# A change to a kernel

A Trainium2 kernel in Tile. Each change is traced through the code before it is run; then its result is given, and at the end why.

## The inputs

From the reference program:

~~~python
D_MODEL = 1024
BATCH = 1
SEQ = 1024
DEPTH = 2
EPS = 1e-6
ROPE_THETA = 10000.0
MASK_VALUE = -1e30
DN_HEADS = 4
DN_DK = 128
DN_DV = 128
DN_CONV = 4
DN_CHUNK = 64
SC_CHANNELS = 512
SC_CONV = 3
HG_HEADS = 4
HG_DK = 128
HG_DV = 128
HG_CHUNK = 64
SWA_PATTERNS = ((128, 1), (512, 4), (2048, 16))
SWA_HEADS = 4
SWA_DH = 128
FFN_HIDDEN = -(-8 * D_MODEL // (3 * 256)) * 256
DN_W = DN_HEADS * DN_DK
DN_VW = DN_HEADS * DN_DV
AB_SPLITS = (2 * DN_W + DN_VW, DN_VW, DN_HEADS, DN_HEADS, SC_CHANNELS, SC_CHANNELS, SC_CHANNELS)
AB_IN = sum(AB_SPLITS)
AB_OUT = DN_VW + SC_CHANNELS
HG_W = HG_HEADS * HG_DK
HG_VW = HG_HEADS * HG_DV
SWA_W = len(SWA_PATTERNS) * SWA_HEADS * SWA_DH
CD_SPLITS = (HG_W, HG_W, HG_VW, HG_VW, SWA_W, SWA_W, SWA_W)
CD_IN = sum(CD_SPLITS)
CD_OUT = HG_VW + SWA_HEADS * SWA_DH
N_EVEN = (DEPTH + 1) // 2
N_ODD = DEPTH // 2
kernel_name = 'hybrid_deltanet_shortconv_hgrn2_dilated_swa'
_drawn_inputs = setup_inputs
def setup_inputs(seed: int = 0) -> dict:
    key = jax.random.key(seed)
    keys = iter(jax.random.split(key, 24))
    f32 = jnp.float32
    def dense(shape, fan_in):
        return jax.random.normal(next(keys), shape, f32) * (fan_in ** -0.5)
    def gain(shape):
        return 1.0 + 0.02 * jax.random.normal(next(keys), shape, f32)
    x = jax.random.normal(next(keys), (BATCH, SEQ, D_MODEL), f32)
    norm_mix_g = gain((DEPTH, D_MODEL))
    norm_ffn_g = gain((DEPTH, D_MODEL))
    norm_final_g = gain((D_MODEL,))
    ab_w_in = dense((N_EVEN, D_MODEL, AB_IN), D_MODEL)
    dn_conv_w = dense((N_EVEN, DN_CONV, 2 * DN_W + DN_VW), DN_CONV)
    dn_a_log = jnp.log(jax.random.uniform(next(keys), (N_EVEN, DN_HEADS), f32, 1.0, 16.0))
    dt = jnp.exp(jax.random.uniform(next(keys), (N_EVEN, DN_HEADS), f32, math.log(1e-3), math.log(1e-1)))
    dn_dt_bias = dt + jnp.log(-jnp.expm1(-dt))
    dn_norm_g = gain((N_EVEN, DN_DV))
    sc_conv_w = dense((N_EVEN, SC_CONV, SC_CHANNELS), SC_CONV)
    ab_w_out = dense((N_EVEN, AB_OUT, D_MODEL), AB_OUT)
    cd_w_in = dense((N_ODD, D_MODEL, CD_IN), D_MODEL)
    hg_lower_bounds = 0.1 * jax.random.normal(next(keys), (N_ODD, HG_W), f32)
    hg_norm_g = gain((N_ODD, HG_DV))
    cd_w_out = dense((N_ODD, CD_OUT, D_MODEL), CD_OUT)
    ffn_w_gate = dense((DEPTH, D_MODEL, FFN_HIDDEN), D_MODEL)
    ffn_w_up = dense((DEPTH, D_MODEL, FFN_HIDDEN), D_MODEL)
    ffn_w_down = dense((DEPTH, FFN_HIDDEN, D_MODEL), FFN_HIDDEN)
    return {'x': x, 'norm_mix_g': norm_mix_g, 'norm_ffn_g': norm_ffn_g, 'norm_final_g': norm_final_g,
            'ab_w_in': ab_w_in, 'dn_conv_w': dn_conv_w, 'dn_a_log': dn_a_log, 'dn_dt_bias': dn_dt_bias,
            'dn_norm_g': dn_norm_g, 'sc_conv_w': sc_conv_w, 'ab_w_out': ab_w_out,
            'cd_w_in': cd_w_in, 'hg_lower_bounds': hg_lower_bounds, 'hg_norm_g': hg_norm_g,
            'cd_w_out': cd_w_out, 'ffn_w_gate': ffn_w_gate, 'ffn_w_up': ffn_w_up, 'ffn_w_down': ffn_w_down}
def setup_inputs(seed=0):
    import zlib
    import numpy as np
    out = dict(_drawn_inputs(seed))
    spreads = {}
    factors = {'norm_ffn_g': 3.262, 'norm_final_g': 2.998, 'dn_norm_g': 7.178, 'hg_norm_g': 8.0}
    for name, (base, spread) in spreads.items():
        noise = np.random.default_rng([zlib.crc32(name.encode()), seed]).standard_normal(out[name].shape)
        drawn = base * np.exp(spread * noise) if base else spread * noise
        out[name] = jnp.asarray(drawn.astype(out[name].dtype))
    for name, factor in factors.items():
        out[name] = (out[name] * factor).astype(out[name].dtype)
    return out
~~~

## The kernel

This version passes the check below. Parts that the changes do not touch are left out, as marked.

~~~python
from contextlib import ExitStack
import numpy as np
import concourse.bass as bass
import concourse.tile as tile
from concourse import mybir
from concourse._compat import with_exitstack
F32 = mybir.dt.float32
F32R = mybir.dt.float32r
I32 = mybir.dt.int32
AF = mybir.ActivationFunctionType
ALU = mybir.AluOpType
PSUM = bass.MemoryType.PSUM
# ... lines 13 to 17 left out
KT = DM // P
NH = 2
HT = 512
# ... lines 21 to 24 left out
KH = KT // 2
# ... lines 26 to 29 left out
R_MIX, R_FFN, R_FIN, R_CONV, R_SC, R_DNG, R_HGG, R_LB, R_ADT, R_END = 0, 16, 32, 40, 88, 100, 101, 102, 106, 114
# ... lines 31 to 41 left out
def hybrid_trunk_kernel(ctx: ExitStack, tc: tile.TileContext, x_t, w_all, w_down, w_ba, vecs, c_f, c_i, c_rope, out):
    nc = tc.nc
    V, S, G, T = nc.vector, nc.scalar, nc.gpsimd, nc.tensor
# ... lines 45 to 53 left out
    ring = ctx.enter_context(pool("ring", side="right"))
# ... lines 55 to 80 left out
        return ring.tile([P, 2, DM], F32R, tag="w", name="w", bufs=4)
# ... lines 82 to 85 left out
            raw = ring.tile([P, DM], F32, tag="raw", name="raw", bufs=2)
# ... lines 87 to 106 left out
    def hk(hn, z, k):
        return hn[k // KH][z][:, k % KH, :]
    def proj(w, hn, order=range(KT), o=None, first=True, last=True, late=False):
# ... lines 110 to 112 left out
    def quarter(pool_=None, name="hn"):
        p, n = (hnp, 8) if pool_ is None else (pool_, 6)
        return tuple(p.tile([P, KH, HT], F32R, tag="hn", name=name + "hl"[z], bufs=n) for z in range(2))
    hd = [[dr.tile([P, KT, HT], F32, name=f"hd{j}{i}") for i in range(NH)] for j in range(3)]
    cat = [[dr.tile([KT, P, HT], F32, name=f"cat{i}{j}") for j in range(NH)] for i in range(2)]
    class Trunk:
# ... lines 119 to 126 left out
        def begin(self, half, src, ds=range(KT)):
            self.h[half] = [self.hp.tile([P, KH, HT], F32, tag=f"h{half}{i}", name=f"h{half}{i}", bufs=1)
# ... lines 129 to 133 left out
        def at(self, half, d):
            return self.h[half][d // KH][:, d % KH, :]
# ... lines 136 to 150 left out
        def sums(self, half, cols=ALL, ahead=0):
# ... lines 152 to 187 left out
        def spread(self, r):
            n = r.shape[1]
            pb = psm()[:, 0:n * P]
            for j in range(n):
                T.transpose(pb[:, j * P:(j + 1) * P], r[:, j:j + 1].to_broadcast([P, P]), ident)
            return pb
        def save(self, half, d, dst):
            dma(dst[:, d, :], self.at(half, d))
        def scale(self, half, row, pb, ks=range(KT)):
            for k in ks:
                h = self.at(half, k)
                V.scalar_tensor_tensor(h, h, vec[:, row + k:row + k + 1], pb, op0=MULT, op1=MULT)
        def norm(self, half, row, dg=None):
            pb = self.spread(self.rms(half) if dg is None else dg)
            hn = [quarter(), quarter()]
            for k in range(KT):
                self.scale(half, row, pb, (k,))
# ... lines 205 to 209 left out
    def norm_first(tr, row, dg):
        pb = tr.spread(dg)
        b11, b21 = quarter(), quarter()
        for i, q in enumerate((b11, b21)):
            for k in (0, 2):
                tr.scale(0, row, pb, range(i * KH + k, i * KH + k + 2))
                splits(q, tr.h[0][i], ((k, k + 2),))
        return b11, b21
    class Up:
        def __init__(self, layer, left):
# ... lines 220 to 225 left out
            self.x, self.y, self.z, self.u2, self.g1, self.c22 = {}, {}, {}, {}, {}, {}
# ... lines 227 to 230 left out
        def raw(self, kind, f, spare=False):
            t = self.left.tile([P, DM], F32, tag="spare", name="raw", bufs=1) if spare else \
                ring.tile([P, DM], F32, tag="raw", name="raw", bufs=2)
            dma(t, self.source(kind, f))
            return t
# ... lines 236 to 248 left out
        def named(self, f, u, left, right):
            v = u.rearrange("p z (k c) -> p z k c", k=KT)
            for i, n in enumerate((left, right)):
                if n:
                    self.units[f][n] = tuple(v[:, z, i * KH:(i + 1) * KH] for z in range(2))
# ... lines 254 to 269 left out
        def prod(self, o, f, name, b, first=True, last=True, ks=range(KH), late=False):
# ... lines 271 to 298 left out
        def p6(self, f, t2):
            self.prod(self.x[f], f, "s2", t2, first=False)
            s = self.u2[f] = self.kept(f < 3, "u2")
# ... lines 302 to 317 left out
        def end12(self, f, b22):
# ... lines 319 to 322 left out
            V.tensor_tensor(h, self.u2.pop(f), z, op=ADD)
# ... lines 324 to 370 left out
        def run(self, tr, row, b11, b21, hx, close, left, right):
            E = mybir.EngineType
            with tc.manual_schedule(engines={E.PE, E.DVE, E.Activation, E.Pool}):
                b22, t3, t4 = self.turn(tr, row, b11, b21, hx, close, left, right)
# ... lines 375 to 426 left out
        def last_pair(self, b11, b21, b22, t1, t2, t3, t4, hx):
# ... lines 428 to 430 left out
                return self.left.tile([P, DM], F32, tag="spare", name="raw", bufs=1)
# ... lines 432 to 434 left out
                return ring.tile([P, DM], F32, tag="raw", name="raw", bufs=2)
# ... lines 436 to 439 left out
            def operand(p=None):
                raw, n = raws.pop(0)
                q = (p or hnp).tile([P, KH, HT], F32R, tag="hn", name="hidq", bufs=6 if p else 8)
# ... lines 443 to 496 left out
        def turn(self, tr, row, b11, b21, hx, close, left, right):
            def sub(eng, dst, x, y):
                eng.tensor_tensor(dst, x, y, op=SUB)
            xa = hx.tile([P, 2, DM], F32, tag="hn", name="xa", bufs=6)
            xu = hx.tile([P, 2, DM], F32R, tag="hn", name="xu", bufs=6)
            for i, kind in enumerate("gu"):
                dma(xa[:, i, :], self.source(kind, 1))
            ga, sa = xa[:, 0, :], xa[:, 1, :]
            w2 = self.raw("g", 2, True)
            u0, g0 = (ring.tile([P, DM], F32, tag="raw", name="raw", bufs=2) for _ in range(2))
            dma(g0, self.source("g", 0))
            dma(u0, self.source("u", 0))
            V.tensor_tensor(sa[:, HT:], sa[:, :HT], sa[:, HT:], op=ADD)
            sub(V, sa[:, :HT], sa[:, HT:], ga[:, :HT])
            split(xu[:, 0, :], xu[:, 1, :], sa)
            self.named(1, xu, "s2", "s1")
            self.part_a(0, g0)
            self.part_a(1, ga)
            self.part_a(2, w2)
            s = self.sums(g0, u0)
            sub(G, u0[:, :HT], g0[:, :HT], u0[:, :HT])
            sub(G, g0[:, HT:], g0[:, HT:], s[:, :HT])
            low = self.prepared(0, s, "s2", "s1")
            self.p1(0, b11)
            low()
# ... lines 522 to 526 left out
            pb = tr.spread(dg)
# ... lines 528 to 533 left out
            (a0, b0), (a1, b1) = tr.h[0], tr.h[1]
# ... lines 535 to 538 left out
            def comb(t, dst, x, y, between=lambda: None):
                for c in (lo, hi):
                    sub(V, dst[:, c, :], x[:, c, :], y[:, c, :])
# ... lines 542 to 547 left out
            def rest(t, src):
                for c in (lo, hi):
                    sub(V, t[1][:, c, :], src[:, c, :], t[0][:, c, :].bitcast(F32))
            tr.scale(1, row, pb, (0,))
            g = [self.snap(0)]
            low = self.prepared(0, u0, "s3", "a22")
            s = self.left.tile([P, DM], F32, tag="s", name="ws", bufs=1)
            sub(G, s[:, HT:], ga[:, HT:], sa[:, :HT])
            tr.scale(1, row, pb, (1, 2, 3))
            comb(t1, a0, a1, a0)
            low()
            u1 = self.raw("u", 1)
            tr.scale(1, row, pb, range(KH, KT))
            low = self.prepared(0, g0, None, "s4")
            low()
            u2 = self.raw("u", 2)
            sub(G, u1[:, :HT], ga[:, :HT], u1[:, :HT])
            rest(t1, a0)
# ... lines 566 to 568 left out
            comb(t2, a0, b1, a0)
            rest(t2, a0)
# ... lines 571 to 573 left out
            V.tensor_tensor(sa[:, HT:], u2[:, :HT], u2[:, HT:], op=ADD)
            sub(V, sa[:, :HT], sa[:, HT:], w2[:, :HT])
            low = self.prepared(2, sa, "s2", "s1")
            sub(G, w2[:, HT:], w2[:, HT:], sa[:, :HT])
            sub(G, u2[:, :HT], w2[:, :HT], u2[:, :HT])
            self.p6(0, t2)
            comb(t3, a1, b1, a1, low)
            self.p6(1, t2)
            rest(t3, a1)
            self.p5(2, t1, psg())
            low = self.prepared(1, u1, "s3", "a22")
            self.p6(2, t2)
            comb(t4, b0, b0, a0, low)
            rest(t4, b0)
            rest(b22, b1)
# ... lines 589 to 602 left out
            low = self.prepared(1, s, None, "s4", us[0])
            low()
            low = self.prepared(2, u2, "s3", "a22", us[1])
            low()
            self.add11(2, g[2])
            self.part(2, w2, None, "s4")
            a, b = self.raw("g", 3), self.raw("u", 3)
            low = self.prepared(3, a, "a11", "a12")
            self.end(0, t4, b22)
            low()
# ... lines 613 to 617 left out
    class Local(Up):
        def __init__(self, left):
# ... lines 620 to 622 left out
            self.b12 = dr.tile([P, KH, HT], F32, name="b12")
            self.units = {f: {} for f in range(len(PAIRS) + 1)}
            self.x, self.y, self.z, self.u2, self.g1, self.c22 = {}, {}, {}, {}, {}, {}
# ... lines 626 to 648 left out
        def silu2(self, f, half, d, x):
            th = self.right.tile([P, HT], F32, tag="sw", name="th", bufs=2)
            S.activation(th, x, AF.Tanh, scale=0.5)
# ... lines 652 to 665 left out
        def decay(self, f, step):
# ... lines 667 to 679 left out
            elif step == 2:
                S.activation(x, x, AF.Exp, scale=-1.0)
            elif step == 3:
                y, c = self.scratch("dy"), self.right.tile([P, HT], F32, tag="c", name="c", bufs=2)
                self.decays[u] += [y, c]
                S.activation(c, x, AF.Ln, scale=self.lb[:, h:h + 1], bias=1.0)
                S.activation(y, x, AF.Ln, scale=1.0, bias=1.0)
            else:
# ... lines 688 to 690 left out
                elif step == 5:
                    S.activation(y, y, AF.Exp, scale=-1.0)
# ... lines 693 to 759 left out
        def add12(self, f):
            h, z = self.u2.pop(f), self.z[f]
# ... lines 762 to 771 left out
        def run(self, tr, row, b11, b21, hx, close, left, right):
# ... lines 773 to 775 left out
            with tc.manual_schedule(engines=engines):
                b22, t3, t4 = self.turn(tr, row, b11, b21, hx, close, left, right)
# ... lines 778 to 798 left out
            n = f + 1
            self.p1(f, b11, True)
            self.copy22(f - 1)
            self.decay(f - 1, 2)
            self.decay(f - 1, 3)
            if not last:
                an = self.raw("g", n, n % 3 == 1)
            else:
                raws = [self.left.tile([P, DM], F32, tag="spare", name="raw", bufs=1),
                        ring.tile([P, DM], F32, tag="raw", name="raw", bufs=2)]
                for raw, j in zip(raws, (8, 9)):
                    dma(raw, w_all[W_AT["cd", j]])
            self.add22(f - 1)
            self.decay(f - 1, 4)
            self.part_b(f, self.s)
            self.sums_late(self.a, self.b, self.s)
            self.p2(f, b21, psm())
            g = self.snap(f)
            self.rope22(f - 1)
            self.decay(f - 1, 5)
            self.decay(f, 0)
            self.end21(f - 1, t4)
            self.add11(f)
            self.part_c(f, self.b)
            self.rope11(f)
            self.decay(f, 1)
            self.end12(f - 1, b22)
            self.p6(f, t2)
            self.rope21(f - 1)
            self.part_d(f, self.a)
            self.decay(f - 1, 6)
            if not last:
                bn = self.raw("u", n, n % 3 == 2)
            self.add12(f - 1)
            if not last:
                self.part_a(n, an)
            self.decay(f - 1, 7)
            self.store()
            self.p5(f, t1, psg())
            if last:
                self.lead_w = [unit(), unit()]
                split(self.lead_w[0][:, 0, :], self.lead_w[0][:, 1, :], raws[0])
                self.lead_raw = raws[1]
            self.rope12(f - 1)
            if not last:
                self.s = self.sums(an, bn)
                self.a, self.b = an, bn
            else:
                self.back = [ring.tile([P, DM], F32, tag="raw", name="raw", bufs=2) for _ in range(2)]
                for i, raw in enumerate(self.back):
                    dma(raw.rearrange("p (k t) -> p k t", k=2), self.b12[:, 2 * i:2 * i + 2, :])
            if f == 3:
                self.bounds()
            self.store()
            self.p7(f, t3)
        def early(self, hx):
            def sub(eng, dst, x, y):
                eng.tensor_tensor(dst, x, y, op=SUB)
            xa = hx.tile([P, 2, DM], F32, tag="hn", name="xa", bufs=6)
            xu = hx.tile([P, 2, DM], F32R, tag="hn", name="xu", bufs=6)
            u0, g0 = (ring.tile([P, DM], F32, tag="raw", name="raw", bufs=2) for _ in range(2))
            dma(g0, self.source("g", 0))
            for i, kind in enumerate("gu"):
                dma(xa[:, i, :], self.source(kind, 1))
            dma(u0, self.source("u", 0))
            w2 = self.raw("g", 2, True)
            ga, sa = xa[:, 0, :], xa[:, 1, :]
            self.part_a(0, g0)
            low1 = self.prepared(1, ga, "a11", "a12")
            V.tensor_tensor(sa[:, HT:], sa[:, :HT], sa[:, HT:], op=ADD)
            sub(V, sa[:, :HT], sa[:, HT:], ga[:, :HT])
            split(xu[:, 0, :], xu[:, 1, :], sa)
            self.named(1, xu, "s2", "s1")
            low2 = self.prepared(2, w2, "a11", "a12")
            s = self.sums(g0, u0)
            sub(G, u0[:, :HT], g0[:, :HT], u0[:, :HT])
            sub(G, g0[:, HT:], g0[:, HT:], s[:, :HT])
            low = self.prepared(0, s, "s2", "s1")
            self.begun = ga, sa, w2, u0, g0, (low1, low, low2)
        def turn(self, tr, row, b11, b21, hx, close, left, right):
# ... lines 879 to 894 stand in the diff
            self.p2(2, b21, psm())
            tr.short.close()
            self.snaps = left("snaps")
            (a0, b0), (a1, b1) = tr.h[0], tr.h[1]
            lo, hi = slice(0, 2), slice(2, 4)
            t1, b22 = quarter(name="t1"), quarter(name="b22")
            t2, t3, t4 = quarter(hx, "t2"), quarter(hx, "t3"), quarter(hx, "t4")
            self.t12 = t1, t2
            def comb(t, dst, x, y, between=lambda: None):
                for c in (lo, hi):
                    sub(V, dst[:, c, :], x[:, c, :], y[:, c, :])
                    high(t, dst, (c,))
                    if c is lo:
                        between()
            def high(t, src, cs=(lo, hi)):
                for c in cs:
                    S.copy(t[0][:, c, :], src[:, c, :])
            def rest(t, src):
                for c in (lo, hi):
                    sub(V, t[1][:, c, :], src[:, c, :], t[0][:, c, :].bitcast(F32))
            g = [self.snap(0)]
# ... lines 916 to 937 stand in the diff
            high(b22, b1)
# ... lines 939 to 949 stand in the diff
            self.p6(2, t2)
            comb(t4, b0, b0, a0, low)
            rest(t4, b0)
            rest(b22, b1)
            close()
            self.right = right("local")
            us = self.take()
            self.right.tile([P, 8], F32, name="pad")
            self.lb, self.omlb = (self.right.tile([P, 4], F32, name=n) for n in ("lb", "omlb"))
            self.lbe = self.right.tile([P, 8], F32, name="lbe")
            self.rmask = self.right.tile([P, HT], F32, name="rmask")
            self.table = self.right.tile([P, 2, T_LEN], F32, name="rope")
            dma(self.table, c_rope)
            dma(self.rmask, c_f[:, C_RM:C_END])
            self.p7(0, t3)
            self.copy22(0)
            self.add22(0)
# ... lines 967 to 972 stand in the diff
            self.add11(2)
            a = self.raw("g", 3)
            self.end21(0, t4)
            self.rope21(0)
            self.part(2, u2, "s3", "a22")
            b = self.raw("u", 3)
            self.end12(0, b22)
            self.add12(0)
            self.part(2, w2, None, "s4")
            self.end21(1, t4)
            self.rope21(1)
            self.part(3, a, "a11", "a12")
            self.end12(1, b22)
            self.add12(1)
            self.s = self.sums(a, b)
            while self.stores or self.adds:
                self.flush()
            self.p7(2, t3)
            self.a, self.b = a, b
            return b22, t3, t4
    def down(layer, up, tr, hx, hr, src, step, after):
        NK = NF // 2
        places = iter("hhxxxx" "hhhhxx" "hhxxxx" "hhhhxx" "hhxxxx" "xxhhhh")
        x = [up.bank, psm(), psm(), psm()]
        z = [psg(), psg(), psu(), psu()]
        def weights(src, n):
            w = unit()
            raw = ring.tile([P, DM], F32, tag="raw", name="raw", bufs=2)
            dma(raw[:, 0:n], src)
            split(w[:, 0, 0:n], w[:, 1, 0:n], raw[:, 0:n])
            return w
        def operand(src, i):
            n = min(2, NK - 2 * i)
            p, b = (hx, 6) if next(places) == "x" else (hnp, 8)
            q = p.tile([P, KH, HT], F32R, tag="hn", name="hidq", bufs=b)
            raw = hr.tile([P, 2, HT], F32, tag="hr", name="hr", bufs=2)
            dma(raw[:, 0:n], src[2 * i:2 * i + n].rearrange("f p t -> p f t"))
            split(q[:, 0:n, :], q[:, 2:2 + n, :], raw[:, 0:n])
            return q
        def add(half, d, o, cols=ALL, done=True):
            h = tr.at(half, d)[:, cols]
            with tc.high_priority(offset=100):
                V.tensor_tensor(h, h, o[:, cols], op=ADD)
            if done:
                after(half, d, cols)
        def last(part, d):
            a, b = slice(0, HT // 2), slice(HT // 2, HT)
            with tc.manual_schedule(engines={mybir.EngineType.PE, mybir.EngineType.DVE}):
                oa, ob = psu(), psm()
                part(oa, range(NK), a)
                add(1, d, oa, a)
                part(ob, range(3), b)
                parts = tr.sums(1, a)
                part(ob, range(3, 5), b)
                r = tr.inverse(*parts)
                part(ob, range(5, 8), b)
                pb = tr.spread(r)
                part(ob, range(8, NK), b)
                scaled(1, a, pb, ((0, 2),))
                add(1, d, ob, b)
                scaled(1, a, pb, ((2, 4), (4, 6)))
                r = tr.rms_direct(1, b)
                scaled(1, a, pb, ((6, 8),))
                scaled(1, b, tr.spread(r))
        def s1_done(q):
            if layer == 1 and q == 3:
                add(1, q, z[q], done=False)
        def s3_done(q):
            add(1, q + 4, x[q], done=False)
            add(1, q + 4, z[q])
        wd, sd = w_down[layer], up.sums_d
        b1, b2 = slice(0, NK), slice(NK, NF)
        products = (
            (wd[0, 0], up.hid[0, b1], x, True, lambda q: add(0, q, x[q], done=False)),
            (wd[0, 1], up.hid[0, b2], z, True, lambda q: add(0, q, z[q])),
            (sd[3], up.ts[0], z, True, s1_done),
            (sd[0], up.ts[1], x, False, lambda q: add(1, q, x[q], done=False)),
            (sd[2], up.ts[2], x, False, s3_done),
            (wd[1, 1], up.ts[3], x, False, lambda q: add(0, q + 4, x[q])),
            (sd[1], up.hid[1, b2], z, False, lambda q: add(1, q, z[q])))
        ops = {0: up.lead}
        for n, (w_src, _, banks, new, then) in enumerate(products):
# ... lines 1055 to 1062 left out
            for q in range(4):
# ... lines 1064 to 1083 left out
                if n < 4 and q % 2 == 0:
                    tr.load(n // 2, src[n // 2], range(n % 2 * KH + q, n % 2 * KH + q + 2))
# ... lines 1086 to 1091 left out
    def out_proj(name, cat_d, tr, src, order, half, hp, ahead=None):
        qs = {}
        for i, k in enumerate(order):
            if k // KH not in qs:
                qs[k // KH] = quarter()
# ... lines 1097 to 1111 left out
        if ahead:
            w = wload((name, 0), (name, 1))
            early = proj(wk(w, 0), qs, order[:KH], psu(), last=False)
# ... lines 1115 to 1117 left out
        for d0, n in ((0, 4), (4, 2), (6, 2)) if layer and not half else ((0, 2), (2, 2), (4, 2), (6, 2)):
# ... lines 1119 to 1127 left out
            for i, o in enumerate(os_):
                if early is not None:
                    o, early = proj(wk(now, 0), qs, order[KH:], early, first=False), None
# ... lines 1131 to 1136 left out
    def mixer_ab(hn, rb, hp, tr, first, later, second, close, wba, steps):
# ... lines 1138 to 1160 left out
        sums = psm()
# ... lines 1162 to 1183 left out
        ka, kb = range(KH), range(KH, KT)
# ... lines 1185 to 1200 left out
        os3.append(proj(wk(wvz, 0), hn[0], (0, 1), last=False))
        u, raw = later
# ... lines 1203 to 1205 left out
        proj(wk(wvz, 0), hn[0], (2,), os3[2], first=False, last=False)
        r = tr.inverse(*parts)
        proj(wk(wvz, 0), hn[0], (3, 4, 5), os3[2], first=False, last=False)
        pb = tr.spread(r)
        proj(wk(wvz, 0), hn[0], (6, 7), os3[2], first=False)
        second(0, (0, 1))
        S.copy(rb[0], pb)
# ... lines 1213 to 1224 left out
        proj(wk(wqk, 1), hn[1], range(1, KT), early[1, 1], first=False)
# ... lines 1226 to 1228 left out
        with ExitStack() as es:
# ... lines 1230 to 1237 left out
            def scalars():
                with ExitStack() as e2:
# ... lines 1240 to 1245 left out
                    S.activation(t1, t1, AF.Exp, scale=-1.0)
# ... lines 1247 to 1335 left out
            if True:
# ... lines 1337 to 1339 left out
                def conv_silu(h, which, w, half, carry, d):
# ... lines 1341 to 1346 left out
                    row = R_CONV + which * 4 + h
                    for j in range(4):
                        src = xp[:, j:j + HT]
                        wj = vec[:, row + 12 * j:row + 12 * j + 1]
# ... lines 1351 to 1355 left out
                    S.activation(th, a, AF.Tanh, scale=0.5)
# ... lines 1357 to 1492 left out
            def delta(yd, xd, load_al, load_cx):
# ... lines 1494 to 1566 left out
                def values(c):
# ... lines 1568 to 1571 left out
                    u2 = None
                    if c < 7:
                        u2 = bt("u2", bufs=1)
                        V.tensor_tensor(u2, v4(pu), hb(sca["cu"][:, c, :]), op=MULT)
                    u = bt("u", bufs=1)
                    S.copy(u, v4(pu))
                    uu[c] = u, u2
                def state(c):
                    cx, sp_, u2 = cxs[c], sts[c], uu[c][1]
                    p2 = psm()
                    for h in range(4):
                        T.matmul(p2[:, h * P:(h + 1) * P], cx[:, h, 0:P], u2[:, h, :], start=True, stop=True)
# ... lines 1584 to 1673 left out
    def mixer_cd(hn, hp, qkd, wv):
# ... lines 1675 to 1679 left out
        with ExitStack() as es:
# ... lines 1681 to 1686 left out
            def v_rows(w, tick, dst, tts=range(8)):
                v = [u.rearrange("p z (k e) -> p z k e", k=KH) for u in w]
                for tt in tts:
# ... lines 1690 to 1692 left out
                    mm3(o[:, 0:256], [(hk(hn[half], 0, k)[:, t], hk(hn[half], 1, k)[:, t], v[k // KH][:, 0, k % KH],
                                       v[k // KH][:, 1, k % KH]) for k in range(KT)])
# ... lines 1695 to 1712 left out
            def halves_of(w, half, tick):
                o = proj(w, hn[half], range(KH), last=False)
                tick(0.5)
                return proj(w, hn[half], range(KH, KT), o, first=False)
# ... lines 1717 to 1849 left out
            def hgrn_gates(tick):
                ws = [wload(("cd", 12 + 2 * i), ("cd", 13 + 2 * i)) for i in range(2)]
                for h in range(4):
                    for half in range(NH):
# ... lines 1854 to 1858 left out
                        S.activation(xg, halves_of(wk(ws[h // 2], h % 2), half, tick), AF.Tanh, scale=0.5)
# ... lines 1860 to 1909 left out
            class Attend:
# ... lines 1911 to 1921 left out
                def scores(self, n):
# ... lines 1923 to 1934 left out
                    for j, jj, m, z in self.blocks(n):
                        mk = swam if m == 2 else swam[:, P:]
                        nm = self.st[:, j, 0:1]
                        with tc.high_priority(offset=200):
                            V.tensor_tensor_reduce(s[:, z], o[:, z], mk, -SCALE, 3e38, ADD, MIN, nm)
                            S.activation(s[:, z], s[:, z], AF.Exp, scale=-1.0, bias=nm, accum_out=self.st[:, j, 1:2])
                def short_scores(self):
# ... lines 1942 to 1950 left out
                    for j in range(8):
                        z = slice(j * 64, (j + 1) * 64)
                        nm = self.st[:, j, 0:1]
                        with tc.high_priority(offset=200):
                            V.tensor_tensor_reduce(s[:, z], o[:, z], swam2, -SCALE, 3e38, ADD, MIN, nm)
                            S.activation(s[:, z], s[:, z], AF.Exp, scale=-1.0, bias=nm, accum_out=self.st[:, j, 1:2])
# ... lines 1957 to 2019 left out
            def combine(h, g, ol, sums):
# ... lines 2021 to 2033 left out
                S.activation(w3, w3, AF.Exp, scale=-1.0)
# ... lines 2035 to 2041 left out
                for p in range(1, 3):
                    for j in range(4):
                        x, w = t[p][:, j, 0:P], w3[:, p, j:j + 1]
                        S.activation(x, x, AF.Copy, scale=w)
# ... lines 2046 to 2128 left out
    tr = Trunk(es)
# ... lines 2130 to 2132 left out
    w0, w1 = ((unit(), ring.tile([P, DM], F32, tag="raw", name="raw", bufs=2)) for _ in range(2))
# ... lines 2134 to 2141 left out
    hn = [[quarter(), quarter()] for _ in range(NH)]
    rb = [hp.tile([P, HT], F32, name=f"rb{half}") for half in range(NH)]
    def scaled_in(half, d):
        x, g = tr.at(half, d), vec[:, R_MIX + d:R_MIX + d + 1]
        hi, lo = hk(hn[half], 0, d), hk(hn[half], 1, d)
        S.activation(hi, x, AF.Copy, scale=g)
        V.scalar_tensor_tensor(lo, x, g, hi.bitcast(F32), op0=MULT, op1=SUB)
    def second(step, ds=None, r=[]):
        if step < 2:
            for d in ds or range(KH * step, KH * step + KH):
# ... lines 2152 to 2161 left out
        u, raw = unit(), ring.tile([P, DM], F32, tag="raw", name="raw", bufs=2)
# ... lines 2163 to 2186 left out
        u, raw = w
# ... lines 2188 to 2197 left out
    ring.tile([P, 24], F32, name="pad")
# ... lines 2199 to 2209 left out
    def finish(half, dg):
        pb = tr.spread(dg)
        for k in range(KT):
            tr.scale(half, R_FIN, pb, (k,))
            if k % 2:
                dma(out[half, k - 1:k + 1].rearrange("k p t -> p k t"), tr.h[half][k // KH][:, k % KH - 1:k % KH + 1, :])
    def gain(half, d, cols=ALL):
        h = tr.at(half, d)[:, cols]
        S.activation(h, h, AF.Copy, scale=vec[:, R_FIN + d:R_FIN + d + 1])
    def scaled(half, cols, pb, ks=((0, 2), (2, 4), (4, 6), (6, 8))):
        for a, b in ks:
            h = tr.h[half][a // KH][:, a % KH:a % KH + b - a, cols]
            V.tensor_tensor(h, h, pb[:, None, :].to_broadcast([P, b - a, pb.shape[1]]), op=MULT)
            dma(out[half, a:b, :, cols].rearrange("k p t -> p k t"), h)
    for layer in range(2):
# ... lines 2225 to 2239 left out
        tr = Trunk(es)
        row = R_FFN + layer * KT
        if layer == 0:
            ahead[0] = tr
        for half in range(NH):
            steps = begun if half + layer == 0 else out_proj(("abo", "cdo")[layer], cat[layer][half], tr, residual[half],
                             ((4, 5, 6, 7, 0, 1, 2, 3), (0, 1, 2, 4, 5, 6, 3, 7))[layer], half, hp)
            for d, _ in enumerate(steps):
# ... lines 2248 to 2251 left out
                if half == 1 and d == 3:
                    b1 = norm_first(tr, row, dg)
        mes.close()
        hes = ExitStack()
        with ExitStack() as fes:
            hx = hes.enter_context(pool("hx"))
            up = Up(layer, fes.enter_context(pool("sums")))
            up.run(tr, row, *b1, hx, es.close, lambda n: fes.enter_context(pool(n)),
# ... lines 2260 to 2262 left out
        with ExitStack() as fes:
# ... lines 2264 to 2267 left out
            def after(half, d, cols):
                with tc.high_priority(offset=100):
                    tr.piece(half, d, cols=cols, n=(d + half * KH) % KT, alone=half == 1)
# ... lines 2271 to 2283 left out
        hn, residual = nxt, hd[1]
# ... lines 2285 to 2347 left out
~~~

## The check

Each version is built for the chip and then run in the instruction-level simulator with its race detector on. The run must end, and the outputs must be finite and agree with the reference within bounds. A version can fail by a data race, a semaphore race, a deadlock, NaN or inf, wrong values, a read of memory that it has not written, or a refusal by the build. The simulator fills memory that was never written with NaN and refuses most reads of bytes that still belong to an earlier tile. Tile gives a tile its slot at its first write; tiles of one tag take their slots in the order in which the code first writes them, while other ready work may be reordered; a deadlock over slots is found when the kernel is built.

## Change 1, to the kernel above

~~~diff
--- before.py
+++ after.py
@@ -879,16 +879,17 @@
             def sub(eng, dst, x, y):
                 eng.tensor_tensor(dst, x, y, op=SUB)
             ga, sa, w2, u0, g0, lows = self.begun
+            lows[0]()
+            lows[2]()
             self.p1(0, b11)
             parts = tr.sums(1)
             y = self.y[0] = psg()
             self.prod(y, 0, "a12", b21, last=False, ks=(0,))
             dg = tr.inverse(*parts)
-            lows[0]()
+            lows[1]()
             self.prod(y, 0, "a12", b21, first=False, ks=(1, 2, 3))
             pb = tr.spread(dg)
-            tr.scale(1, row, pb, (0,))
-            lows[2]()
+            tr.scale(1, row, pb, range(KH))
             self.p1(1, b11)
             self.p2(1, b21, psg())
             self.p1(2, b11)
@@ -916,22 +917,19 @@
             low = self.prepared(0, u0, "s3", "a22")
             s = self.left.tile([P, DM], F32, tag="s", name="ws", bufs=1)
             sub(G, s[:, HT:], ga[:, HT:], sa[:, :HT])
-            tr.scale(1, row, pb, (1, 2, 3))
             dma(self.b12, a1)
             comb(t1, a0, a1, a0)
-            lows[1]()
-            rest(t1, a0)
             low()
             u1 = self.raw("u", 1)
+            rest(t1, a0)
             tr.scale(1, row, pb, range(KH, KT))
             low = self.prepared(0, g0, None, "s4")
-            low()
             u2 = self.raw("u", 2)
-            sub(G, u1[:, :HT], ga[:, :HT], u1[:, :HT])
             self.p5(0, t1, psm())
             self.p5(1, t1, psm())
             g.append(self.snap(1))
             comb(t2, a0, b1, a0)
+            low()
             rest(t2, a0)
             self.add11(0)
             g.append(self.snap(2))
@@ -939,11 +937,10 @@
             V.tensor_tensor(sa[:, HT:], u2[:, :HT], u2[:, HT:], op=ADD)
             sub(V, sa[:, :HT], sa[:, HT:], w2[:, :HT])
             low = self.prepared(2, sa, "s2", "s1")
-            sub(G, w2[:, HT:], w2[:, HT:], sa[:, :HT])
-            sub(G, u2[:, :HT], w2[:, :HT], u2[:, :HT])
             self.p6(0, t2)
             comb(t3, a1, b1, a1, low)
             self.p6(1, t2)
+            sub(V, u1[:, :HT], ga[:, :HT], u1[:, :HT])
             rest(t3, a1)
             self.p5(2, t1, psg())
             low = self.prepared(1, u1, "s3", "a22")
@@ -967,6 +964,8 @@
             self.p7(1, t3)
             self.copy22(1)
             self.add22(1)
+            sub(V, w2[:, HT:], w2[:, HT:], sa[:, :HT])
+            sub(V, u2[:, :HT], w2[:, :HT], u2[:, :HT])
             self.add11(1)
             low = self.prepared(1, s, None, "s4", us)
             low()
~~~

### Trace

1. The diff, in order.
   - Hunk 1: `lows[0]()` and `lows[2]()` move ahead of `p1(0, b11)`. `lows[1]()` moves between the two parts of the "a12" product. `tr.scale` by `pb` now covers blocks 0 to 3 at once.
   - Hunk 2: the later scale of (1, 2, 3) and the later `lows[1]()` go. `rest(t1, a0)` moves after `low()` and `raw("u", 1)`. The low part of `prepared(0, g0, None, "s4")` moves behind `raw("u", 2)` and `comb(t2, ...)`. The G subtraction into `u1` goes.
   - Hunk 3: the G subtractions into `w2` and `u2` go. The one into `u1` returns on V after `p6(1, t2)`.
   - Hunk 4: the subtractions into `w2` and `u2` return on V after `add22(1)`. They read `sa`, a half of `xa` in pool `hx`, tag "hn", 6 slots.

2. Low parts. `self.begun` gives `lows` as (low1, low, low2): unit 1 a11/a12, unit 0 s2/s1, unit 2 a11/a12. `p1(1, b11)` comes after `lows[0]()`, `p1(2, b11)` after `lows[2]()`, and `p5(0, t1)` and `p6(0, t2)` after `lows[1]()`. Each completion precedes its likely readers, so the reordering supplies the same bytes.

3. Scaling. Does anything read unscaled `a1`, or scaled `a1` too soon? `parts = tr.sums(1)` precedes the scale, and `dma(self.b12, a1)` follows it. Blocks 0 to 3 are scaled once, 4 to 7 once, and `pb` has the same last reader before `p5(0, t1, psm())`. This closes.

4. Tag "raw", 2 slots: `g0` and `u0`. `u1` takes `u0`'s slot once `prepared(0, u0, ...)` and its `low()` have finished. `u2` needs `g0`'s slot, and `g0`'s final reader is now the `low()` after `comb(t2, ...)`. Does that `low()` need `u2`? It concerns `g0` and the s4 unit. The first V reader of `u2`, `V.tensor_tensor(sa[:, HT:], u2...)`, stands after it. The load is merely later; no loop forms there.

5. The subtraction into `u1`. `ga` is `xa[:, 0, :]`; the overwrites of `sa` touch only `xa[:, 1, :]`. The V subtraction precedes `prepared(1, u1, "s3", "a22")`. The values are unchanged, and SBUF operands are legal on V. The same holds for the moved `w2` and `u2` subtractions: `part(2, u2, ...)` and `part(2, w2, ...)` come later, and no printed line overwrites `sa[:, :HT]` in between.

6. Slots of `hx`, tag "hn". `early` allocates `xa` [P, 2, 1024] and `xu`: two slots of 8 KiB per partition. `quarter(hx, ...)` allocates two tiles each for t2, t3 and t4, also with `bufs=6`. That is 8 tiles for 6 slots. By the end of `rest(t3, a1)` the holders are xa, xu, t2 high, t2 low, t3 high, t3 low: all 6.

7. Can t2 or t3 give up a slot for t4? `self.t12 = t1, t2` keeps t2, and the later per-unit code runs `self.p6(f, t2)` and `self.p7(f, t3)`; the latter's t3 is returned from `turn`. Both are still read for units 3 onward. Only xa and xu can be released for t4's two tiles.

8. xu holds s2/s1 of unit 1, last read by `p6(1, t2)`, before `comb(t4, ...)`. Its slot can serve t4 high, written by `S.copy` in `high`. t4 low is first written by `rest(t4, b0)` on V and must get xa's slot.

9. xa's accessors before the change: the G subtractions into `s`, `u1` and `w2`, and `prepared(2, sa, ...)` with its low inside `comb(t3, ...)`. All preceded `rest(t4, b0)`. Now the last is `sub(V, w2[:, HT:], w2[:, HT:], sa[:, :HT])`, placed after `close()`, `p7(0, t3)` and `add22(1)`. A release waits on every accessor.

10. Is V's order fixed? `turn` runs inside `tc.manual_schedule(engines=engines)`. The lines defining `engines` for `Local` are left out; `Up.run` names DVE in its set, and the hand-placed V lines have the same form. With V in written order, `rest(t4, b0)` waits for xa's release, xa's release waits for the `w2` subtraction, and that stands behind `rest(t4, b0)` on V. If the xa slot went to t4 high instead, `rest(t4, b0)` still reads `t[0]`, so the cycle stays. The Trainium skill page on PSUM states the VectorE queue is strict FIFO, so the chip would not escape it either.

11. Weighing: steps 2 to 5 yield no wrong value. The slot cycle of steps 6 to 10 does not depend on timing and would be met while slots are assigned, before any simulation. The remaining doubt is the unprinted engine set. The forecast is a deadlock found by the build.

Verdict before the run: it deadlocks (chance of passing: 6 in 100).

### Result

The version deadlocked.

~~~text
DeadlockException: Deadlock detected!
Tile raw_9750 (needed by I-9751, InstDMACopy from kernel.py::234) is waiting for a slot of tag 'spare' of pool 'sums' (bufs=1); all of that tag's slots are held by raw_9298.
Tile t4l_9439 (needed by I-9578, InstTensorTensor from kernel.py::880) is waiting for a slot of tag 'hn' of pool 'hx' (bufs=6); all of that tag's slots are held by t2h_9434, t2l_9435, t3h_9436, t3l_9437, t4h_9438, xa_9290.
Tile raw_9659 (needed by I-9660, InstDMACopy from kernel.py::234) is waiting for a slot of tag 'raw' (without tag= or offset=, a tile's tag is its name) of pool 'ring' (bufs=2); all of that tag's slots are held by raw_9462, raw_9637.
If the tiles on a line above must be live at the same time, raise bufs= for their tag or give some of them another tag.
  line 2342, in kernel: with _tile.TileContext(nc) as tc:
~~~

## Trying a fix

Steps 9 and 10 found it: the message's t4l_9439, first written by `rest(t4, b0)`, wants the `hx` slot of xa_9290, whose last reader, the `w2` subtraction, stands behind it on V. That subtraction must precede `rest(t4, b0)`; the `u2` one reads no `xa` and stays.

~~~diff
--- before.py
+++ after.py
@@ -943,4 +943,5 @@
             sub(V, u1[:, :HT], ga[:, :HT], u1[:, :HT])
             rest(t3, a1)
+            sub(V, w2[:, HT:], w2[:, HT:], sa[:, :HT])
             self.p5(2, t1, psg())
             low = self.prepared(1, u1, "s3", "a22")
@@ -965,5 +966,4 @@
             self.copy22(1)
             self.add22(1)
-            sub(V, w2[:, HT:], w2[:, HT:], sa[:, :HT])
             sub(V, u2[:, :HT], w2[:, :HT], u2[:, :HT])
             self.add11(1)
~~~

All readers of `xa` now precede `rest(t4, b0)` on V or run on engines that do not wait for it, so the sixth slot comes free. The waits on "raw" and "spare" lie behind V's stop and should go with it. The values stay: `sa[:, :HT]` is final, and `w2[:, HT:]` is next needed by `part(2, w2, None, "s4")`. No tile is added. The risk is a second fault, hidden so far, in the reordered low parts. Chance of passing: 88 in 100.

The patched version passed the check.

The pass confirms that moving the one `w2` subtraction ahead of `rest(t4, b0)` is enough for the check, and the check finds no second fault behind the cycle. It does not show a run on a chip. The patch cures the fault: the subtraction stays on V as the change wanted, and only its place after `add22(1)` is given up. By the code, just before `rest(t4, b0)`, after `comb(t4, b0, b0, a0, low)`, should do too.

## Why change 1 failed

The rule comes from the message together with the order of the code: a tile that inherits a slot is first written only after every access to the slot's holder, so on an engine kept in written order the holder's last access has to stand before that first write. Before the change G did the `w2` subtraction, ahead of `p6(0, t2)`. G did not wait for `rest(t4, b0)`, so `xa` could be released in time.

On a chip. The build stops while the instructions are being ordered, so no program exists and nothing reaches a chip.

The trace in hindsight. The forecast was right. Steps 6 to 10 decided it. The message lists five of step 6's six holders, with t4h in place of `xu`, as step 8 had it. One sentence is false: step 1 says that the moved subtractions into `w2` and `u2` both read `sa`, but only the one into `w2` does; the one into `u2` reads `w2` and `u2`. Step 9 names the right reader, so the forecast does not suffer. Its list of `xa`'s accessors before the change leaves out the loads, `prepared(1, ga, "a11", "a12")` and the V writes of `sa`, among others; those precede `rest(t4, b0)` too. Step 10 rested on the left-out definition of `engines` for `Local`. The reported deadlock, and the pass of the patched version after a mere move on V, are consistent with V kept in written order, which very likely settles that doubt. Step 4's late `u2` load is no cause: the patched version keeps it and passes.

To carry over. When a read of a tile is moved later on an engine under `manual_schedule`, count the slots of that tile's tag and check that the moved read does not wait, through its place on its own engine or through other engines, for the first write of the tile that must inherit the slot. Where both are on that engine, the read has to come first.
